# A change to a kernel

A Trainium2 kernel in Tile. Each change is traced through the code before it is run; then its result is given, and at the end why.

## The inputs

From the reference program:

~~~python
D_MODEL = 1024
BATCH = 1
SEQ = 2048
DEPTH = 1
DEC_BATCH = 1
DEC_SEQ = 512
PAST_LEN = 128
GRID_W = 64
Q_BLOCK = 128
ROPE_THETA = 10000.0
EPS = 1e-6
A_HEADS = 8
A_KV_HEADS = 2
A_HEAD_DIM = 64
A_WIDTH = A_HEADS * A_HEAD_DIM
B_HEADS = 8
B_NOPE = 64
B_ROPE = 32
B_V = 64
B_Q_RANK = 384
B_KV_RANK = 256
B_WIDTH = B_HEADS * B_V
IN_SIZES = (A_HEADS * A_HEAD_DIM, A_KV_HEADS * A_HEAD_DIM, A_KV_HEADS * A_HEAD_DIM, A_WIDTH,
            B_Q_RANK, B_KV_RANK, B_ROPE, B_WIDTH, D_MODEL, D_MODEL)
IN_WIDTH = sum(IN_SIZES)
kernel_name = 'hybrid_gqa_mla_encoder'
_drawn_inputs = setup_inputs
def setup_inputs(seed: int = 0) -> dict:
    key = jax.random.key(seed)
    ks = jax.random.split(key, 20)
    f32 = jnp.float32
    def nrm(k, shape, s):
        return jax.random.normal(k, shape, f32) * s
    def gain(k, d):
        return 1.0 + 0.02 * jax.random.normal(k, (DEPTH, d), f32)
    return {
        'x_prompt': jax.random.normal(ks[0], (BATCH, SEQ, D_MODEL), f32),
        'x_sample': jax.random.normal(ks[1], (DEC_BATCH, DEC_SEQ, D_MODEL), f32),
        'c_prompt': jax.random.normal(ks[2], (BATCH, D_MODEL), f32),
        'c_sample': jax.random.normal(ks[3], (DEC_BATCH, D_MODEL), f32),
        'ada_w': nrm(ks[4], (DEPTH, D_MODEL, 3 * D_MODEL), 0.2 * D_MODEL ** -0.5),
        'ada_b': nrm(ks[5], (DEPTH, 3 * D_MODEL), 0.02),
        'pre_norm_g': gain(ks[6], D_MODEL),
        'post_norm_g': gain(ks[7], D_MODEL),
        'w_in': nrm(ks[8], (DEPTH, D_MODEL, IN_WIDTH), D_MODEL ** -0.5),
        'a_q_norm_g': gain(ks[9], A_HEAD_DIM),
        'a_k_norm_g': gain(ks[10], A_HEAD_DIM),
        'b_q_norm_g': gain(ks[11], B_Q_RANK),
        'b_q_up': nrm(ks[12], (DEPTH, B_Q_RANK, B_HEADS * (B_NOPE + B_ROPE)), B_Q_RANK ** -0.5),
        'b_kv_norm_g': gain(ks[13], B_KV_RANK),
        'b_kv_up': nrm(ks[14], (DEPTH, B_KV_RANK, B_HEADS * (B_NOPE + B_V)), B_KV_RANK ** -0.5),
        'a_out': nrm(ks[15], (DEPTH, A_WIDTH, D_MODEL), A_WIDTH ** -0.5),
        'b_out': nrm(ks[16], (DEPTH, B_WIDTH, D_MODEL), B_WIDTH ** -0.5),
        'w_o': nrm(ks[17], (DEPTH, D_MODEL, D_MODEL), D_MODEL ** -0.5),
    }
def setup_inputs(seed=0):
    import zlib
    import numpy as np
    out = dict(_drawn_inputs(seed))
    spreads = {}
    factors = {'pre_norm_g': 8.0,
     'post_norm_g': 8.0,
     'a_q_norm_g': 8.0,
     'a_k_norm_g': 8.0,
     'b_q_norm_g': 8.0,
     'b_kv_norm_g': 8.0}
    for name, (base, spread) in spreads.items():
        noise = np.random.default_rng([zlib.crc32(name.encode()), seed]).standard_normal(out[name].shape)
        drawn = base * np.exp(spread * noise) if base else spread * noise
        out[name] = jnp.asarray(drawn.astype(out[name].dtype))
    for name, factor in factors.items():
        out[name] = (out[name] * factor).astype(out[name].dtype)
    return out
~~~

## The kernel

This version passes the check below. Parts that the changes do not touch are left out, as marked.

~~~python
import numpy as np
import concourse.bass as bass
import concourse.tile as tile
from concourse import mybir
from concourse.masks import make_identity
F32 = mybir.dt.float32
F32R = mybir.dt.float32r
AF = mybir.ActivationFunctionType
ALU = mybir.AluOpType
AX = mybir.AxisListType
PSUM = bass.MemoryType.PSUM
DRAM = bass.MemoryType.DRAM
P = 128
D = 1024
KD = D // P
NP_TOK = 2048
NS_TOK = 512
NTOK = NP_TOK + NS_TOK
CH = 512
NCH = NTOK // CH
EPS = 1e-6
SC_A = 64 ** -0.5
SC_B = 96 ** -0.5
C_AQ, C_AG, C_BQ, C_BKV, C_BG = 0, 768, 1280, 1664, 1952
def emit(tc, x_prompt, x_sample, c_prompt, c_sample, ada_w, ada_b, pre_g, post_g, w_in,
# ... lines 26 to 29 left out
    def nm(s):
        uid[0] += 1
        return f"{s}_{uid[0]}"
    def dma(out, in_):
        nc.sync.dma_start(out=out, in_=in_)
    def x_rows(t0, n):
        if t0 < NP_TOK:
            return x_prompt[0, t0:t0 + n, :]
        return x_sample[0, t0 - NP_TOK:t0 - NP_TOK + n, :]
    def y_rows(t0, n):
        if t0 < NP_TOK:
            return y_prompt[0, t0:t0 + n, :]
        return y_sample[0, t0 - NP_TOK:t0 - NP_TOK + n, :]
    def f32(ap):
        return ap.bitcast(F32)
    def split(src, h, l):
        nc.scalar.copy(out=h, in_=src)
        nc.vector.tensor_tensor(out=l, in0=src, in1=f32(h), op=ALU.subtract)
    def rstd(pool, ss, n, width):
        r = pool.tile([P, width], F32, tag="rs", name=nm("rs"), bufs=4)
        nc.gpsimd.tensor_scalar(out=r, in0=ss, scalar1=1.0 / n, scalar2=EPS, op0=ALU.mult, op1=ALU.add)
        r2 = pool.tile([P, width], F32, tag="rs2", name=nm("rs2"), bufs=4)
        nc.gpsimd.tensor_tensor(out=r2, in0=r, in1=mhalf[:, 0:width], op=ALU.pow)
        return r2
    def rope(pool, ps3, cc, ss, H, d, r, out3):
        hf = d // 2
        t1 = pool.tile([P, H, d], F32, tag="rp1", name=nm("rp1"), bufs=2)
        t2 = pool.tile([P, H, d], F32, tag="rp2", name=nm("rp2"), bufs=2)
        def bc(a, w):
            return a.unsqueeze(1).to_broadcast([P, H, w])
# ... lines 60 to 67 left out
    dram_cm = tc.tile_pool(name="dram", bufs=1, space=DRAM)
    const_cm = tc.tile_pool(name="const", bufs=1)
    with dram_cm as dram, const_cm as const:
        def dt(name, *shape):
            return dram.tile(list(shape), F32, name=name)
        aq_s = [dt(f"aq{s}", 4, P, NTOK) for s in "hl"]
        ak_s = [dt(f"ak{s}", P, NTOK) for s in "hl"]
        va_s = dt("va", NTOK, 2, P)
        lq_s = [dt(f"lq{s}", 3, P, NTOK) for s in "hl"]
        lk_s = [dt(f"lk{s}", 2, P, NTOK) for s in "hl"]
        kr_s = [dt(f"kr{s}", 32, NTOK) for s in "hl"]
        bqn_s = [dt(f"bqn{s}", 4, P, NTOK) for s in "hl"]
        bqr_s = [dt(f"bqr{s}", 256, NTOK) for s in "hl"]
        bkn_s = [dt(f"bkn{s}", 4, P, NTOK) for s in "hl"]
        vb_s = dt("vb", NTOK, 8, P)
        g_s = [dt("ga", 4, P, NTOK), dt("gb", 4, P, NTOK)]
        m_s = [dt("ma", 8, P, NTOK), dt("mb", 8, P, NTOK)]
        o_s = [dt("oa", 4, P, NTOK), dt("ob", 4, P, NTOK)]
        sums = [dt("sa", NCH, 2, 8, CH), dt("sb", NCH, 2, 8, CH)]
        rsum = [dt("ra", NCH, 8, CH), dt("rb", NCH, 8, CH)]
        tabs = dt("tabs", NP_TOK, 256)
        gp_s = dt("gps", 16, P)
        ident = const.tile([P, P], F32, name="ident")
        make_identity(nc, ident)
        mhalf = const.tile([P, 8], F32, name="mhalf")
        nc.gpsimd.memset(mhalf, -0.5)
        av = const.tile([P, 8, 2], F32, name="av")
        bv = const.tile([P, 8, 2], F32, name="bv")
        env = locals()
        h4 = in_proj(tc, nc, env)
        wt = attention(tc, nc, env, h4)
        tail(tc, nc, env, wt)
class Pool:
    def __init__(self, tc, name, side="left", space=None):
        kw = {"side": side} if space is None else {"space": space}
        self.cm = tc.tile_pool(name=name, bufs=1, reuse_waits="tile", **kw)
        self.pool = self.cm.__enter__()
    def tile(self, *a, **k):
        return self.pool.tile(*a, **k)
    def close(self):
        self.cm.__exit__(None, None, None)
class NS:
    def __init__(self, d):
        self.__dict__.update(d)
def in_proj(tc, nc, env):
    e = NS(env)
    dma, nm, split, rope, f32 = e.dma, e.nm, e.split, e.rope, e.f32
    ip = Pool(tc, "ip", "left")
    pp = Pool(tc, "ip_ps", space=PSUM)
    ha = Pool(tc, "ha", "right")
    xp = [Pool(tc, "xp", "right")]
    sp = [None]
    ada = Pool(tc, "ada", "right")
    def mm_bank():
        return pp.tile([P, CH], F32, tag="mm", name=nm("mm"), bufs=5)
    def tr_bank():
        return pp.tile([P, CH], F32, tag="tr", name=nm("tr"), bufs=3)
    xt = {}
    def load_x(c):
        tiles = []
        for tt in range(4):
            t = xp[0].tile([P, D], F32, tag="x", name=nm("x"), bufs=7)
            dma(t, e.x_rows(c * CH + tt * P, P))
            tiles.append(t)
        xt[c] = tiles
    vec = ip.tile([56, P], F32, name="vec")
    dma(vec[0:8, :], e.c_prompt[0].rearrange("(k p) -> k p", p=P))
# ... lines 135 to 140 left out
    vecT = ip.tile([P, 56], F32, name="vecT")
    nc.vector.tensor_copy(out=vecT, in_=vps[:, 0:56])
    cs = ip.tile([P, 16], F32, name="cs")
    nc.scalar.activation(out=cs, in_=vecT[:, 0:16], func=AF.Exp, scale=-1.0)
    nc.vector.tensor_scalar(out=cs, in0=cs, scalar1=1.0, scalar2=None, op0=ALU.add)
    nc.vector.reciprocal(out=cs, in_=cs)
    nc.vector.tensor_tensor(out=cs, in0=cs, in1=vecT[:, 0:16], op=ALU.mult)
    csv = cs.rearrange("p (g k) -> p k g", k=8)
    def ada_third(third, pool, tag, bufs):
        mps = [mm_bank() for _ in range(2)]
        for k in range(KD):
            w = pool.tile([P, D], F32, tag=tag, name=nm("wada"), bufs=bufs)
            dma(w, e.ada_w[0, k * P:(k + 1) * P, third * D:(third + 1) * D])
            for hf in range(2):
                nc.tensor.matmul(mps[hf][0:2, :], lhsT=csv[:, k, :], rhs=w[:, hf * CH:(hf + 1) * CH],
                                 start=(k == 0), stop=(k == KD - 1))
        row = pool.tile([2, D], F32, tag=tag, name=nm("mrow"), bufs=bufs)
        for hf in range(2):
            nc.vector.tensor_copy(out=row[:, hf * CH:(hf + 1) * CH], in_=mps[hf][0:2, :])
        ps = tr_bank()
        for f in range(8):
            nc.tensor.transpose(out=ps[:, 2 * f:2 * f + 2], in_=row[:, f * P:(f + 1) * P], identity=e.ident[0:2, 0:2])
        return ps[:, 0:16].rearrange("p (f g) -> p f g", g=2)
    def bvec(i):
        return vecT[:, i:i + 8].unsqueeze(2).to_broadcast([P, 8, 2])
    load_x(0)
    m1 = ada_third(1, ada, "ada", 8)
    nc.vector.tensor_tensor(out=e.av, in0=m1, in1=bvec(40), op=ALU.add)
    nc.vector.tensor_scalar(out=e.av, in0=e.av, scalar1=1.0, scalar2=None, op0=ALU.add)
    nc.vector.tensor_tensor(out=e.av, in0=e.av, in1=bvec(16), op=ALU.mult)
    m0 = ada_third(0, ada, "ada", 8)
    nc.vector.tensor_tensor(out=e.bv, in0=m0, in1=bvec(32), op=ALU.add)
    hts = {}
    def stat(c):
        if c not in xt:
            load_x(c)
        for t in xt[c]:
            ss = ip.tile([P, 2], F32, tag="ss2", name=nm("ss2"), bufs=4)
            for hf in range(2):
                junk = ip.tile([P, CH], F32, tag="junk", name=nm("junk"), bufs=1)
                nc.scalar.activation(out=junk, in_=t[:, hf * CH:(hf + 1) * CH], func=AF.Square,
                                     accum_out=ss[:, hf:hf + 1])
            nc.gpsimd.tensor_tensor(out=ss[:, 0:1], in0=ss[:, 0:1], in1=ss[:, 1:2], op=ALU.add)
            r = e.rstd(ip, ss[:, 0:1], D, 1)
            nc.vector.tensor_scalar(out=t, in0=t, scalar1=r, scalar2=None, op0=ALU.mult)
    def prep(c, first):
        g = 0 if c < 4 else 1
        tiles = xt.pop(c)
        pool = ha if first else ip
        hh = pool.tile([P, KD, CH], F32R, tag="hh", name=nm("hh"), bufs=1)
        hl = pool.tile([P, KD, CH], F32R, tag="hl", name=nm("hl"), bufs=1)
        for k in range(KD):
            ps = tr_bank()
            for tt in range(4):
                nc.tensor.transpose(out=ps[:, tt * P:(tt + 1) * P], in_=tiles[tt][:, k * P:(k + 1) * P],
                                    identity=e.ident)
            nc.scalar.activation(out=ps, in_=ps, func=AF.Identity, scale=e.av[:, k, g:g + 1],
# ... lines 198 to 200 left out
    def load_w(c0, n):
        out = []
        for kh in range(2):
            raw = ip.tile([P, 4, 384], F32, tag="wraw", name=nm("wraw"), bufs=2)
            dma(raw[:, :, 0:n], e.w_in[0, kh * 512:(kh + 1) * 512, c0:c0 + n].rearrange("(k p) n -> p k n", p=P))
            h = ip.tile([P, 4, 384], F32R, tag="wh", name=nm("wh"), bufs=4)
            l = ip.tile([P, 4, 384], F32R, tag="wl", name=nm("wl"), bufs=4)
            nc.scalar.copy(out=h[:, :, 0:n], in_=raw[:, :, 0:n])
            nc.gpsimd.tensor_tensor(out=l[:, :, 0:n], in0=raw[:, :, 0:n], in1=f32(h[:, :, 0:n]), op=ALU.subtract)
            out.append((h, l))
        return out
    gq = ip.tile([P, 64], F32, name="gq")
    gk = ip.tile([P, 64], F32, name="gk")
    dma(gq, e.aq_g[0].partition_broadcast(P))
    dma(gk, e.ak_g[0].partition_broadcast(P))
    gbq = ip.tile([P, 384], F32, name="gbq")
    gbk = ip.tile([P, 256], F32, name="gbk")
    dma(gbq, e.bq_g[0].partition_broadcast(P))
    dma(gbk, e.bkv_g[0].partition_broadcast(P))
    def make_tables():
        for c in range(4):
            ta = sp[0].tile([P, 4, P], F32, tag="rot", name=nm("ta"), bufs=6)
            dma(ta, e.tab_a[c * CH:(c + 1) * CH, :].rearrange("(t p) d -> p t d", p=P))
            tb = sp[0].tile([P, 4, 256], F32, tag="tab", name=nm("tb"), bufs=2)
            def gb(g, a, b):
                return g[:, a:b].unsqueeze(1).to_broadcast([P, 4, b - a])
# ... lines 227 to 232 left out
    def tm_mm(w, n, c, tt):
        ps = mm_bank()
        hh, hl = hts[c]
        i = 0
        for k in range(KD):
            wh, wl = (a[:, k % 4, 0:n] for a in w[k // 4])
            a = hh[:, k, tt * P:(tt + 1) * P]
            b = hl[:, k, tt * P:(tt + 1) * P]
            for lt, rt in ((a, wh), (a, wl), (b, wh)):
                nc.tensor.matmul(ps[:, 0:n], lhsT=lt, rhs=rt, start=(i == 0), stop=(i == 23))
                i += 1
        return ps
    def heads_stat(ps, H):
        sq = sp[0].tile([P, 384], F32, tag="sq", name=nm("sq"), bufs=2)
        nc.scalar.activation(out=sq[:, 0:H * 64], in_=ps[:, 0:H * 64], func=AF.Square)
        ss = sp[0].tile([P, 8], F32, tag="ss8", name=nm("ss8"), bufs=2)
        nc.vector.tensor_reduce(out=ss[:, 0:H], in_=sq[:, 0:H * 64].rearrange("p (h d) -> p h d", d=64),
                                axis=AX.X, op=ALU.add)
        return e.rstd(sp[0], ss[:, 0:H], 64, H)
    def rot_tile():
        return sp[0].tile([P, 384], F32, tag="rot", name=nm("rot"), bufs=6)
    def to_fm(tiles, c0, m, dst):
        ps = tr_bank()
        for tt in range(4):
            nc.tensor.transpose(out=ps[0:m, tt * P:(tt + 1) * P], in_=tiles[tt][:, c0:c0 + m], identity=e.ident)
        h = sp[0].tile([P, CH], F32R, tag="oh", name=nm("oh"), bufs=2)
        l = sp[0].tile([P, CH], F32R, tag="ol", name=nm("ol"), bufs=2)
        split(ps[0:m, :], h[0:m, :], l[0:m, :])
        dma(dst[0], f32(h[0:m, :]))
        dma(dst[1], f32(l[0:m, :]))
    tab = {}
    def tok0(c):
        return (c % 4) * CH
    def heads3(ap, d):
        return ap.rearrange("p (h d) -> p h d", d=d)
    def proc_a1(w, c):
        tb = sp[0].tile([P, 4, 256], F32, tag="tab", name=nm("tab"), bufs=2)
        dma(tb, e.tabs[tok0(c):tok0(c) + CH, :].rearrange("(t p) d -> p t d", p=P))
        tab[c] = tb
        tiles = []
# ... lines 273 to 280 left out
    def proc_a2(w, c):
        tb = tab.pop(c)
        tiles = []
        for tt in range(4):
# ... lines 285 to 291 left out
            v = sp[0].tile([P, 2, 2, 64], F32R, tag="va", name=nm("va"), bufs=2)
# ... lines 293 to 298 left out
    def lat_norm(ps, n, gain, out):
        sq = sp[0].tile([P, 384], F32, tag="sq", name=nm("sq"), bufs=2)
        ss = sp[0].tile([P, 1], F32, tag="ss1", name=nm("ss1"), bufs=4)
        nc.scalar.activation(out=sq[:, 0:n], in_=ps[:, 0:n], func=AF.Square, accum_out=ss)
        r = e.rstd(sp[0], ss, n, 1)
        nc.vector.scalar_tensor_tensor(out=out, in0=ps[:, 0:n], scalar=r, in1=gain, op0=ALU.mult, op1=ALU.mult)
    def proc_b1(w, c):
        tiles = []
        for tt in range(4):
            ps = tm_mm(w, 384, c, tt)
            o = rot_tile()
            lat_norm(ps, 384, gbq, o)
            tiles.append(o)
        for k in range(3):
            to_fm(tiles, k * P, P, [s[k, :, c * CH:(c + 1) * CH] for s in e.lq_s])
    def proc_b2(w, c):
        tb = sp[0].tile([P, 4, 64], F32, tag="tbb", name=nm("tbb"), bufs=2)
        dma(tb, e.tab_b[tok0(c):tok0(c) + CH, :].rearrange("(t p) d -> p t d", p=P))
        tiles = []
# ... lines 318 to 327 left out
    def gate_group(c0, n):
        def proc(w, c):
            for f in range(n // P):
                ps = mm_bank()
                for _ in gate_mm(nc, ps, hts[c], lambda k: [a[:, k % 4, f * P:(f + 1) * P] for a in w[k // 4]]):
                    pass
                g = ip.tile([P, CH], F32, tag="gt", name=nm("gt"), bufs=3)
                nc.scalar.activation(out=g, in_=ps, func=AF.Sigmoid)
                dst, silu = gate_dst(e, c0 + f * P)
                if silu:
                    nc.vector.tensor_tensor(out=g, in0=ps, in1=g, op=ALU.mult)
                dma(dst[:, c * CH:(c + 1) * CH], g)
                yield
        return proc
    def gate_vec():
        m2 = ada_third(2, xp[0], "x", 7)
        gpf = ip.tile([P, 2, 8], F32, name="gpf")
        nc.vector.tensor_tensor(out=gpf.rearrange("p g f -> p f g"), in0=m2, in1=bvec(48), op=ALU.add)
        nc.vector.tensor_tensor(out=gpf, in0=gpf, in1=vecT[:, 24:32].unsqueeze(1).to_broadcast([P, 2, 8]),
                                op=ALU.mult)
        gps = tr_bank()
        nc.tensor.transpose(out=gps[0:16, 0:P], in_=gpf.rearrange("p g f -> p (g f)"), identity=e.ident)
        gpr = ip.tile([16, P], F32, name="gpr")
        nc.vector.tensor_copy(out=gpr, in_=gps[0:16, 0:P])
        dma(e.gp_s, gpr)
# ... lines 353 to 356 left out
    sets = [(0, 1), (2, 3), (4,)]
# ... lines 358 to 363 left out
    stat(0)
    prep(0, True)
    ada.close()
    sp[0] = Pool(tc, "sp", "right")
    make_tables()
    up = ups = None
    for n, (si, kind, g) in enumerate(todo):
        w = loaded.pop(n)
        cset = sets[si]
        if n == 0:
            stat(1)
        if n + 1 < len(todo):
            loaded[n + 1] = load_w(*todo[n + 1][2][:2])
        last = n + 1 < len(todo) and todo[n + 1][0] != si
        for ci, c in enumerate(cset):
            if n == 0 and ci == 1:
                prep(1, False)
            if kind == "tm":
                g[2](w, c)
            else:
                for _ in gate_group(*g)(w, c):
                    if ups is not None:
                        next(ups, None)
                        if next(ups, None) is None:
                            ups = None
                            up.close()
                            xp[0] = Pool(tc, "xp", "right")
                            sp[0] = Pool(tc, "sp", "right")
                            for cn in sets[si + 1]:
                                stat(cn)
            if last and ci < len(sets[si + 1]):
                prep(sets[si + 1][ci], ci == 0)
        if kind == "tm" and g is tm_groups[-1]:
            if si == 0:
                gate_vec()
            sp[0].close()
            xp[0].close()
            if si < len(sets) - 1:
                up = Pool(tc, "up", "right")
                ups = up_proj(tc, nc, e, up, mm_bank, cset)
    ip.close()
    fl = Pool(tc, "fl", "right")
    cur = [mm_bank]
    filler = late_gates(nc, e, fl, lambda: cur[0](), hts[4])
    up = Pool(tc, "up", "right")
    for _ in up_proj(tc, nc, e, up, mm_bank, sets[-1]):
        for _ in range(12):
            next(filler)
    up.close()
    pp.close()
    return ha, fl, filler, cur
def gate_dst(e, col):
    if col < C_BG:
        return e.g_s[0][(col - C_AG) // P], True
    if col < C_BG + 512:
        return e.g_s[1][(col - C_BG) // P], True
    j = (col - C_BG - 512) // P
    return e.m_s[j // 8][j % 8], False
def gate_mm(nc, ps, ht, w):
    hh, hl = ht
    i = 0
    for k in range(KD):
        wh, wl = w(k)
        for lt, rt in ((wh, hh), (wh, hl), (wl, hh)):
            nc.tensor.matmul(ps, lhsT=lt, rhs=rt[:, k, :], start=(i == 0), stop=(i == 23))
            i += 1
            yield True
def late_gates(nc, e, fl, bank, ht):
    c = NCH - 1
    cols = [C_AG + i * P for i in range(4)] + [C_BG + i * P for i in range(20)]
    def load(col):
        raw = fl.tile([P, KD, P], F32, tag="raw", name=e.nm("raw"), bufs=1)
        e.dma(raw, e.w_in[0, :, col:col + P].rearrange("(k p) n -> p k n", p=P))
        h = fl.tile([P, KD, P], F32R, tag="h", name=e.nm("fh"), bufs=2)
        l = fl.tile([P, KD, P], F32R, tag="l", name=e.nm("fl"), bufs=2)
        nc.scalar.copy(out=h, in_=raw)
        nc.gpsimd.tensor_tensor(out=l, in0=raw, in1=e.f32(h), op=ALU.subtract)
        return h, l
    nxt = load(cols[0])
    for i, col in enumerate(cols):
        h, l = nxt
        if i + 1 < len(cols):
            nxt = load(cols[i + 1])
        ps = bank()
        for n, _ in enumerate(gate_mm(nc, ps, ht, lambda k: (h[:, k, :], l[:, k, :]))):
            if n == 23:
                g = fl.tile([P, CH], F32, tag="g", name=e.nm("fg"), bufs=1)
                nc.scalar.copy(out=g, in_=ps)
                e.dma(gate_dst(e, col)[0][:, c * CH:(c + 1) * CH], g)
            yield True
def up_proj(tc, nc, e, up, bank, chunks):
    dma, nm, split, rope, f32 = e.dma, e.nm, e.split, e.rope, e.f32
    wq_n = [up.tile([P, 3, CH], F32R, name=nm(f"wqn{s}")) for s in "hl"]
    wq_r = [up.tile([P, 3, 256], F32R, name=nm(f"wqr{s}")) for s in "hl"]
    wk_n = [up.tile([P, 2, CH], F32R, name=nm(f"wkn{s}")) for s in "hl"]
    wk_v = [up.tile([P, 2, CH], F32R, name=nm(f"wkv{s}")) for s in "hl"]
    for k in range(2):
        raw = up.tile([P, 1024], F32, tag="lath", name=nm("uraw"), bufs=1)
# ... lines 462 to 466 left out
    for k in range(3):
        raw = up.tile([P, 768], F32, tag="latl", name=nm("uraw"), bufs=1)
        dma(raw, e.b_q_up[0, k * P:(k + 1) * P, :])
        rv = raw.rearrange("p (h e) -> p h e", e=96)
        for dst, a, b in ((wq_n, 0, 64), (wq_r, 64, 96)):
            d0, d1 = (t[:, k, :].rearrange("p (h d) -> p h d", h=8) for t in dst)
            split(rv[:, :, a:b], d0, d1)
    def mm3(ps, nk, st, mv):
        i = 0
        for k in range(nk):
            for a, b in ((0, 0), (0, 1), (1, 0)):
                nc.tensor.matmul(ps, lhsT=st(a, k), rhs=mv(b, k), start=(i == 0), stop=(i == 3 * nk - 1))
                i += 1
    def out_fm(ps, dst):
        h = up.tile([P, CH], F32R, tag="uh", name=nm("uh"), bufs=2)
        l = up.tile([P, CH], F32R, tag="ul", name=nm("ul"), bufs=2)
        split(ps, h, l)
        dma(dst[0], f32(h))
        dma(dst[1], f32(l))
    def latents(src, nk, sl):
        t = [up.tile([P, nk, CH], F32R, tag=f"lat{s}", name=nm("lat"), bufs=1) for s in "hl"]
        for s in range(2):
            dma(f32(t[s]), src[s][:, :, sl].rearrange("k p t -> p k t"))
        return t
    for c in chunks:
        sl = slice(c * CH, (c + 1) * CH)
        lk = latents(e.lk_s, 2, sl)
        for hp in range(4):
            fs = slice(hp * P, (hp + 1) * P)
            ps = bank()
            mm3(ps, 2, lambda a, k: wk_n[a][:, k, fs], lambda b, k: lk[b][:, k, :])
            out_fm(ps, [s[hp, :, sl] for s in e.bkn_s])
            yield True
        for tt in range(4):
            ts = slice(tt * P, (tt + 1) * P)
            ps = bank()
            mm3(ps, 2, lambda a, k: lk[a][:, k, ts], lambda b, k: wk_v[b][:, k, :])
            v = up.tile([P, 8, 2, 64], F32R, tag="uv", name=nm("uv"), bufs=1)
            split(ps.rearrange("p (h d) -> p h d", d=64), v[:, :, 0, :], v[:, :, 1, :])
            a = c * CH + tt * P
            dma(e.vb_s[a:a + P], f32(v).rearrange("p h s d -> p h (s d)"))
            yield True
        lq = latents(e.lq_s, 3, sl)
        for hp in range(4):
            fs = slice(hp * P, (hp + 1) * P)
            ps = bank()
            mm3(ps, 3, lambda a, k: wq_n[a][:, k, fs], lambda b, k: lq[b][:, k, :])
            out_fm(ps, [s[hp, :, sl] for s in e.bqn_s])
            yield True
        tb = up.tile([P, 4, 64], F32, tag="utb", name=nm("utb"), bufs=1)
        t0 = (c % 4) * CH
        dma(tb, e.tab_b[t0:t0 + CH, :].rearrange("(t p) d -> p t d", p=P))
        rts = []
        for tt in range(4):
            ts = slice(tt * P, (tt + 1) * P)
            ps = bank()
            mm3(ps[:, 0:256], 3, lambda a, k: lq[a][:, k, ts], lambda b, k: wq_r[b][:, k, :])
            rt = up.tile([P, 256], F32, tag="urt", name=nm("urt"), bufs=4)
            rope(up, ps[:, 0:256].rearrange("p (h d) -> p h d", d=32), tb[:, tt, 0:32], tb[:, tt, 32:64],
                 8, 32, None, rt.rearrange("p (h d) -> p h d", d=32))
            rts.append(rt)
            yield True
        for q in range(2):
            ps = bank()
            for tt in range(4):
                nc.tensor.transpose(out=ps[:, tt * P:(tt + 1) * P], in_=rts[tt][:, q * P:(q + 1) * P],
                                    identity=e.ident)
            out_fm(ps, [s[q * P:(q + 1) * P, sl] for s in e.bqr_s])
            yield True
class Job:
    pass
LEAD = 5
BACK = 2
def attention(tc, nc, env, h4):
    e = NS(env)
    dma, nm, f32 = e.dma, e.nm, e.f32
    ha, fl, filler, cur = h4
    with tc.tile_pool(name="at", bufs=1, side="left", reuse_waits="tile") as at, \
            tc.tile_pool(name="at_ps", bufs=1, space=PSUM, reuse_waits="tile") as pp:
        def pv_bank():
            return pp.tile([P, CH], F32, tag="pv", name=nm("pv"), bufs=3)
        def mp_bank():
            return pp.tile([P, CH], F32, tag="mp", name=nm("mp"), bufs=2)
        cur[0] = pv_bank
        onesr = at.tile([P, 64], F32R, name="onesr")
        nc.vector.memset(f32(onesr), 1.0)
        k3a = at.tile([P, NTOK], F32R, name="k3a")
        nc.vector.memset(f32(k3a), 0.0)
        nc.vector.memset(f32(k3a[64:65, :]), 1.0)
        k3s = [k3a[:, 0:NP_TOK], k3a[:, NP_TOK:NTOK]]
        qzs = []
        for i in range(3):
            qz = at.tile([P, CH], F32R, name=f"qz{i}")
            nc.vector.memset(f32(qz), 0.0)
            qzs.append(qz)
        vts = [[], []]
        for smp, n, m in ((0, 16, 2), (1, 4, 2)):
            for i in range(m):
                v = at.tile([P, n, 192], F32R, name=f"vt{smp}{i}")
                nc.vector.memset(f32(v[:, :, 0:64]), 1.0)
                vts[smp].append(v)
        kcur = {"n": [0, 0]}
        def load_k(br, kv, smp):
            key = (br, kv, smp)
            if key in kcur:
                return kcur[key]
            t0, n = (NP_TOK, NS_TOK) if smp else (0, NP_TOK)
            nk = n // P
            sl = slice(t0, t0 + n)
            k1 = at.tile([P, n], F32R, tag=f"k1{smp}", name=nm("k1"), bufs=2)
            k2 = at.tile([P, n], F32R, tag=f"k2{smp}", name=nm("k2"), bufs=2)
            vt = vts[smp][kcur["n"][smp] % len(vts[smp])]
            kcur["n"][smp] += 1
            rows = slice(64 * (kv % 2), 64 * (kv % 2) + 64)
            if br == 0:
                nc.vector.memset(f32(k2[64:128, 0:n]), 0.0)
                nc.vector.memset(f32(k2[64:65, 0:n]), 1.0)
                for s in range(2):
                    dma(f32(k1[64 * s:64 * s + 64, :]), e.ak_s[s][rows, sl])
                dma(f32(k2[0:64, :]), e.ak_s[0][rows, sl])
                vsrc = e.va_s[sl, kv, :]
            else:
                for s in range(2):
                    dma(f32(k1[64 * s:64 * s + 64, :]), e.bkn_s[s][kv // 2, rows, sl])
                dma(f32(k2[0:64, :]), e.bkn_s[0][kv // 2, rows, sl])
                for s in range(2):
                    dma(f32(k2[64 + 32 * s:96 + 32 * s, :]), e.kr_s[s][:, sl])
                vsrc = e.vb_s[sl, kv, :]
            dma(f32(vt[:, :, 64:192]), vsrc.rearrange("(t p) d -> p t d", p=P))
            if br == 1 and ("k3", smp) not in kcur:
                dma(f32(k3s[smp][0:32, :]), e.kr_s[0][:, sl])
                kcur["k3", smp] = True
            kcur[key] = (k1, k2, vt)
            return kcur[key]
        def keys(br, h, c):
            return load_k(br, h // 4 if br == 0 else h, int(c == 4))
        def q_src(br, h, c):
            sl = slice(c * CH, (c + 1) * CH)
            rows = slice(64 * (h % 2), 64 * (h % 2) + 64)
            return [s[h // 2, rows, sl] for s in (e.aq_s if br == 0 else e.bqn_s)], \
                [s[32 * h:32 * h + 32, sl] for s in e.bqr_s]
        def start(i, br, h, c):
            j = Job()
            j.br, j.h, j.c = br, h, c
            smp = int(c == 4)
            j.nk = (NS_TOK if smp else NP_TOK) // P
            j.nc = j.nk // 4
            j.k1, j.k2, j.vt = keys(br, h, c)
            j.k3 = k3s[smp]
            qn, qr = q_src(br, h, c)
            j.qz = qzs[i % 3]
            j.qm = at.tile([P, CH], F32R, tag="qm", name=nm("qm"), bufs=4)
            if br == 0:
                dma(f32(j.qm), qn[0].partition_broadcast(2))
                j.km = j.k1
                j.scale = SC_A
            else:
                dma(f32(j.qm[0:64, :]), qn[0])
                dma(f32(j.qm[64:128, :]), qr[0].partition_broadcast(2))
                j.km = j.k2
                j.scale = SC_B
            j.mx = at.tile([P, 4, 4], F32, tag="mx", name=nm("mx"), bufs=3)
            return j
        def start_main(i, br, h, c):
# ... lines 631 to 635 left out
            q1 = at.tile([P, CH], F32R, tag="q1", name=nm("q1"), bufs=2)
            q2 = at.tile([P, CH], F32R, tag="q2", name=nm("q2"), bufs=2)
            dma(f32(q1), qn[0].partition_broadcast(2))
            dma(f32(q2[0:64, :]), qn[1])
            dma(f32(q2[64:128, :]), qr[0].partition_broadcast(2))
            dma(f32(qz[0:32, :]), qr[1])
            return lambda j, ks: ((j.k1[:, ks], q1), (j.k2[:, ks], q2), (j.k3[:, ks], qz))
        def max_stream(specs, jobs):
            for i, sp in enumerate(specs):
                j = start(i, *sp)
                jobs.append(j)
                for qt in range(4):
                    for kc in range(j.nc):
                        ps = mp_bank()
                        nc.tensor.matmul(ps, lhsT=j.qm[:, qt * P:(qt + 1) * P], rhs=j.km[:, kc * CH:(kc + 1) * CH],
                                         start=True, stop=True)
                        nc.vector.tensor_reduce(out=j.mx[:, qt, kc:kc + 1], in_=ps, axis=AX.X, op=ALU.max)
                        if (qt, kc) != (3, j.nc - 1):
                            yield True
                if j.nc > 1:
                    m = at.tile([P, 4], F32, tag="m1", name=nm("m1"), bufs=2)
                    nc.vector.tensor_reduce(out=m, in_=j.mx, axis=AX.X, op=ALU.max)
                else:
                    m = j.mx[:, :, 0]
                def row(j=j, m=m):
                    ps = mp_bank()
                    for qt in range(4):
                        nc.tensor.transpose(out=ps[0:1, qt * P:(qt + 1) * P], in_=m[:, qt:qt + 1], identity=e.ident)
                    nc.scalar.mul(out=j.qz[64:65, :], in_=ps[0:1, :], mul=-1.0)
                later(2, row)
                yield True
        def scores(j, kt):
            ks = slice(kt * P, (kt + 1) * P)
            if kt == 0:
                j.acc = at.tile([P, 2, CH], F32, tag="acc", name=nm("acc"), bufs=2)
                j.hs, j.ls = [], []
            st = pp.tile([P, CH], F32, tag="st", name=nm("st"), bufs=3)
            ps = j.passes(j, ks)
            for i, (a, b) in enumerate(ps):
                nc.tensor.matmul(st, lhsT=a, rhs=b, start=(i == 0), stop=(i == len(ps) - 1))
            if kt % 2 == 0:
                j.hs.append(at.tile([P, 2, CH], F32R, tag="ph", name=nm("ph"), bufs=4))
            h = j.hs[-1][:, kt % 2, :]
            nc.scalar.activation(out=h, in_=st, func=AF.Exp, scale=j.scale)
            nc.scalar.activation(out=st, in_=st, func=AF.Exp, scale=j.scale)
            l = at.tile([P, CH], F32R, tag="pl", name=nm("pl"), bufs=4)
            nc.vector.tensor_tensor(out=l, in0=st, in1=f32(h), op=ALU.subtract)
            j.ls.append(l)
            if kt % 2 == 1 and kt > 1:
                nc.gpsimd.tensor_tensor(out=j.acc, in0=f32(j.hs[0]) if kt == 3 else j.acc, in1=f32(j.hs[-1]),
                                        op=ALU.add)
        def values(j, kt):
            if kt == 0:
                j.X = pv_bank()
                j.Y = pv_bank()
            a, b = kt == 0, kt == j.nk - 1
            nc.tensor.matmul(j.X, lhsT=j.vt[:, kt, 64:192], rhs=j.hs[kt // 2][:, kt % 2, :], start=a, stop=b)
            nc.tensor.matmul(j.Y, lhsT=j.vt[:, kt, 0:128], rhs=j.ls[kt], start=a, stop=b)
            if b:
                finish(j)
        def finish(j):
            acc = j.acc
            xs = at.tile([P, CH], F32, tag="xs", name=nm("xs"), bufs=1)
            ys = at.tile([P, CH], F32, tag="ys", name=nm("ys"), bufs=2)
            nc.scalar.copy(out=xs, in_=j.X)
            nc.scalar.copy(out=ys, in_=j.Y)
            s = at.tile([64, CH], F32, tag="s", name=nm("s"), bufs=1)
# ... lines 703 to 706 left out
            ah = at.tile([P, CH], F32R, tag="ah", name=nm("ah"), bufs=1)
            al = at.tile([P, CH], F32R, tag="al", name=nm("al"), bufs=1)
            nc.scalar.copy(out=ah, in_=acc[:, 0, :])
            nc.gpsimd.tensor_tensor(out=al, in0=acc[:, 0, :], in1=f32(ah), op=ALU.subtract)
            def sums():
                Z = mp_bank()
# ... lines 713 to 718 left out
                if j.h == 7:
                    rr = at.tile([P, 2, 32], F32, tag="rr", name=nm("rr"), bufs=2)
                    dma(rr, sm.rearrange("s h (i q) -> (h i) s q", q=32))
                    nc.gpsimd.tensor_tensor(out=rr[:, 0, :], in0=rr[:, 0, :], in1=rr[:, 1, :], op=ALU.add)
                    nc.vector.reciprocal(out=rr[:, 0, :], in_=rr[:, 0, :])
                    dma(e.rsum[j.br][j.c].rearrange("h (i q) -> (h i) q", q=32), rr[:, 0, :])
            later(6, sums)
        specs = [(br, h, c) for br in range(2) for h in range(8) for c in range(5)]
        nks = [NS_TOK // P if sp[2] == 4 else NP_TOK // P for sp in specs] + [0]
        jobs = []
        clock = [0]
        queue = []
        def later(steps, f):
            queue.append((clock[0] + steps, f))
        def due(last=False):
            while queue and (last or queue[0][0] <= clock[0]):
                queue.pop(0)[1]()
        stream = max_stream(specs, jobs)
        done = [0]
        def advance(to):
            while done[0] < to and next(stream, None) is not None:
                done[0] += 1
        steps = [(i, kt) for i, n in enumerate(nks[:-1]) for kt in range(n)]
        wt = None
        with tc.manual_schedule(engines={mybir.EngineType.PE}):
            advance(nks[0] + LEAD)
            due(True)
            passes = {0: start_main(0, *specs[0])}
            for g in range(len(steps) + BACK):
                clock[0] = g
                if g < len(steps):
                    i, kt = steps[g]
                    if kt == 0:
                        for k in range(i + 1, min(i + 4, len(specs))):
                            keys(*specs[k])
                        if i + 1 < len(specs):
                            passes[i + 1] = start_main(i + 1, *specs[i + 1])
                        jobs[i].passes = passes.pop(i)
                        if specs[i][0] == 1 and wt is None:
                            for _ in filler:
                                pass
                            fl.close()
                            ha.close()
                            wt = Pool(tc, "wt", "right")
                            wa = load_ab(nc, e, wt, wt, e.a_out, "wa")
                    scores(jobs[i], kt)
                advance(nks[0] + LEAD + g + 1)
                due()
                if g < len(steps) and specs[i][0] == 0:
                    next(filler, None)
                if g >= BACK:
                    i, kt = steps[g - BACK]
                    values(jobs[i], kt)
            due(True)
    return wt, wa
def load_ab(nc, e, pool, rawpool, src, name):
    w = [pool.tile([P, 4, D], F32R, name=f"{name}{s}") for s in "hl"]
    for k in range(4):
        load_split(nc, e, rawpool, w, src, k)
    return w
def load_split(nc, e, pool, dst, src, k):
    raw = pool.tile([P, D], F32, tag="raw", name=e.nm("raw"), bufs=2)
    e.dma(raw, src[0, k * P:(k + 1) * P, :])
    nc.scalar.copy(out=dst[0][:, k, :], in_=raw)
    nc.gpsimd.tensor_tensor(out=dst[1][:, k, :], in0=raw, in1=e.f32(dst[0][:, k, :]), op=ALU.subtract)
def tail(tc, nc, env, wt_):
    e = NS(env)
    dma, nm, split, f32 = e.dma, e.nm, e.split, e.f32
    T = 256
    wt, wa = wt_
    with tc.tile_pool(name="tl", bufs=1, side="left", reuse_waits="tile") as tl, \
            tc.tile_pool(name="tl_ps", bufs=1, space=PSUM, reuse_waits="tile") as pp:
        wab = [wa, load_ab(nc, e, tl, wt, e.b_out, "wb")]
        wo = [tl.tile([P, KD, D], F32R, name=f"wo{s}") for s in "hl"]
        for k in range(KD):
            load_split(nc, e, wt, wo, e.w_o, k)
        def load(t0):
            sl = slice(t0, t0 + T)
            out = []
            for br in range(2):
                o = tl.tile([P, 4, T], F32, tag="o", name=nm("o"), bufs=2)
                gt = tl.tile([P, 4, T], F32, tag="g", name=nm("g"), bufs=1)
                rt = tl.tile([P, 4, T], F32, tag="rt", name=nm("rt"), bufs=1)
# ... lines 802 to 808 left out
                if t0 >= NP_TOK:
                    sg = tl.tile([P, 4, T], F32, tag="rt", name=nm("sg"), bufs=1)
# ... lines 811 to 817 left out
        for t0 in range(0, NTOK, T):
            sl = slice(t0, t0 + T)
            if t0 in (0, NP_TOK):
                gp = tl.tile([P, D], F32, tag="gp", name=nm("gp"), bufs=1)
# ... lines 822 to 824 left out
            for br in range(2):
                h = tl.tile([P, 4, T], F32R, tag=f"yh{br}", name=nm("yh"), bufs=1)
                l = tl.tile([P, 4, T], F32R, tag=f"yl{br}", name=nm("yl"), bufs=1)
# ... lines 828 to 831 left out
            mh = tl.tile([P, KD, T], F32R, tag="mh", name=nm("mh"), bufs=1)
            ml = tl.tile([P, KD, T], F32R, tag="ml", name=nm("ml"), bufs=1)
            for d in range(KD):
                mt = tl.tile([P, 2, T], F32, tag="mt", name=nm("mt"), bufs=3)
# ... lines 836 to 839 left out
                ps = pp.tile([P, 2, T], F32, tag="ab", name=nm("ab"), bufs=3)
# ... lines 841 to 851 left out
            for tt in range(T // P):
                xt = tl.tile([P, D], F32, tag="x", name=nm("x"), bufs=2)
                dma(xt, e.x_rows(t0 + tt * P, P))
                ts = slice(tt * P, (tt + 1) * P)
                ss = tl.tile([P, 2], F32, tag="ss", name=nm("ss"), bufs=2)
                zs = []
                for hf in range(2):
                    fs = slice(hf * CH, (hf + 1) * CH)
                    z = pp.tile([P, CH], F32, tag="z", name=nm("z"), bufs=4)
# ... lines 861 to 865 left out
                    junk = tl.tile([P, CH], F32, tag="t", name=nm("junk"), bufs=2)
                    nc.scalar.activation(out=junk, in_=z, func=AF.Square, accum_out=ss[:, hf:hf + 1])
                    zs.append(z)
                sm = tl.tile([P, 1], F32, tag="sm", name=nm("sm"), bufs=2)
                nc.gpsimd.tensor_tensor(out=sm, in0=ss[:, 0:1], in1=ss[:, 1:2], op=ALU.add)
                r = e.rstd(tl, sm, D, 1)
                for hf in range(2):
                    fs = slice(hf * CH, (hf + 1) * CH)
                    t = tl.tile([P, CH], F32, tag="t", name=nm("t"), bufs=2)
# ... lines 875 to 878 left out
_INS = ['x_prompt', 'x_sample', 'c_prompt', 'c_sample', 'ada_w', 'ada_b', 'pre_norm_g', 'post_norm_g', 'w_in',
        'a_q_norm_g', 'a_k_norm_g', 'b_q_norm_g', 'b_q_up', 'b_kv_norm_g', 'b_kv_up', 'a_out', 'b_out', 'w_o']
_OUTS = [((1, NP_TOK, D), 'float32'), ((1, NS_TOK, D), 'float32')]
def rope_table(n, d):
    pos = np.arange(n)
    row = (pos // 64).astype(np.float32)
    col = (pos % 64).astype(np.float32)
    da = d // 2
    inv = np.float32(10000.0) ** (-np.arange(0, da, 2, dtype=np.float32) / np.float32(da))
    inv = inv.astype(np.float32)
    ang = np.concatenate([row[:, None] * inv, col[:, None] * inv], axis=-1)
    c, s = np.cos(ang), np.sin(ang)
    return np.ascontiguousarray(np.concatenate([c, c, -s, s], axis=-1).astype(np.float32))
def kernel(**inputs):
# ... lines 893 to 896 left out
    for name in _INS:
        a = np.ascontiguousarray(inputs[name])
        arrays[f"in_{name}"] = a
        args.append(nc.dram_tensor(f"in_{name}", a.shape, mybir.dt.from_np(a.dtype), kind="ExternalInput").ap())
    for name, d in (("tab_a", 64), ("tab_b", 32)):
        a = rope_table(NP_TOK, d)
        arrays[name] = a
        args.append(nc.dram_tensor(name, a.shape, mybir.dt.from_np(a.dtype), kind="ExternalInput").ap())
    for i, (shape, dtype) in enumerate(_OUTS):
        args.append(nc.dram_tensor(f"out_{i}", shape, mybir.dt.from_np(np.dtype(dtype)), kind="ExternalOutput").ap())
# ... lines 907 to 911 left out
~~~

## The check

Each version is built for the chip and then run in the instruction-level simulator with its race detector on. The run must end, and the outputs must be finite and agree with the reference within bounds. A version can fail by a data race, a semaphore race, a deadlock, NaN or inf, wrong values, a read of memory that it has not written, or a refusal by the build. The simulator fills memory that was never written with NaN and refuses most reads of bytes that still belong to an earlier tile. Tile gives a tile its slot at its first write; tiles of one tag take their slots in the order in which the code first writes them, while other ready work may be reordered; a deadlock over slots is found when the kernel is built.

## Change 1, to the kernel above

~~~diff
--- before.py
+++ after.py
@@ -106,6 +106,10 @@
         return self.pool.tile(*a, **k)
     def close(self):
         self.cm.__exit__(None, None, None)
+UP_LAG = 8
+UP_FILL = 96
+LEAD = 7
+BACK = 3
 class NS:
     def __init__(self, d):
         self.__dict__.update(d)
@@ -164,11 +168,11 @@
     def bvec(i):
         return vecT[:, i:i + 8].unsqueeze(2).to_broadcast([P, 8, 2])
     load_x(0)
-    m1 = ada_third(1, ada, "ada", 8)
+    m1 = ada_third(1, ada, "ada", 10)
     nc.vector.tensor_tensor(out=e.av, in0=m1, in1=bvec(40), op=ALU.add)
     nc.vector.tensor_scalar(out=e.av, in0=e.av, scalar1=1.0, scalar2=None, op0=ALU.add)
     nc.vector.tensor_tensor(out=e.av, in0=e.av, in1=bvec(16), op=ALU.mult)
-    m0 = ada_third(0, ada, "ada", 8)
+    m0 = ada_third(0, ada, "ada", 10)
     nc.vector.tensor_tensor(out=e.bv, in0=m0, in1=bvec(32), op=ALU.add)
     hts = {}
     def stat(c):
@@ -382,7 +386,8 @@
                 g[2](w, c)
             else:
                 for _ in gate_group(*g)(w, c):
-                    if ups is not None:
+                    tiles += 1
+                    if ups is not None and tiles > UP_LAG:
                         next(ups, None)
                         if next(ups, None) is None:
                             ups = None
@@ -401,17 +406,24 @@
             if si < len(sets) - 1:
                 up = Pool(tc, "up", "right")
                 ups = up_proj(tc, nc, e, up, mm_bank, cset)
+                next(ups)
+                tiles = 0
     ip.close()
     fl = Pool(tc, "fl", "right")
     cur = [mm_bank]
     filler = late_gates(nc, e, fl, lambda: cur[0](), hts[4])
     up = Pool(tc, "up", "right")
-    for _ in up_proj(tc, nc, e, up, mm_bank, sets[-1]):
-        for _ in range(12):
+    ups = up_proj(tc, nc, e, up, mm_bank, sets[-1])
+    next(ups)
+    def rest():
+        for _ in range(UP_FILL):
             next(filler)
-    up.close()
-    pp.close()
-    return ha, fl, filler, cur
+        for _ in ups:
+            for _ in range(8):
+                next(filler)
+        up.close()
+        pp.close()
+    return ha, fl, filler, cur, rest
 def gate_dst(e, col):
     if col < C_BG:
         return e.g_s[0][(col - C_AG) // P], True
@@ -491,6 +503,8 @@
     for c in chunks:
         sl = slice(c * CH, (c + 1) * CH)
         lk = latents(e.lk_s, 2, sl)
+        if c == chunks[0]:
+            yield True
         for hp in range(4):
             fs = slice(hp * P, (hp + 1) * P)
             ps = bank()
@@ -535,12 +549,64 @@
             yield True
 class Job:
     pass
-LEAD = 5
-BACK = 2
 def attention(tc, nc, env, h4):
     e = NS(env)
     dma, nm, f32 = e.dma, e.nm, e.f32
-    ha, fl, filler, cur = h4
+    ha, fl, filler, cur, rest = h4
+    kp = Pool(tc, "kp", "left")
+    kv = [[], []]
+    for i in range(2):
+        kv[0].append([kp.tile([P, NP_TOK], F32R, name=f"k{s}{i}") for s in (1, 2)]
+                     + [kp.tile([P, NP_TOK // P, 192], F32R, name=f"vt{i}")])
+    kv[1].append([kp.tile([P, NS_TOK], F32R, name=f"sk{s}") for s in (1, 2)]
+                 + [kp.tile([P, NS_TOK // P, 192], F32R, name="svt")])
+    for k1, k2, vt in kv[0] + kv[1]:
+        nc.vector.memset(f32(k2[64:128, :]), 0.0)
+        nc.vector.memset(f32(k2[64:65, :]), 1.0)
+        nc.vector.memset(f32(vt[:, :, 0:64]), 1.0)
+    k3s = []
+    for n in (NP_TOK, NS_TOK):
+        k3 = kp.tile([P, n], F32R, name="k3")
+        nc.gpsimd.memset(f32(k3), 0.0)
+        nc.gpsimd.memset(f32(k3[64:65, :]), 1.0)
+        k3s.append(k3)
+    qzs = []
+    for i in range(3):
+        qz = kp.tile([P, CH], F32R, name=f"qz{i}")
+        nc.vector.memset(f32(qz), 0.0)
+        qzs.append(qz)
+    onesr = kp.tile([P, 64], F32R, name="onesr")
+    nc.vector.memset(f32(onesr), 1.0)
+    kcur = {"n": [0, 0]}
+    def load_k(br, kvh, smp):
+        key = (br, kvh, smp)
+        if key in kcur:
+            return kcur[key]
+        t0, n = (NP_TOK, NS_TOK) if smp else (0, NP_TOK)
+        sl = slice(t0, t0 + n)
+        k1, k2, vt = kv[smp][kcur["n"][smp] % len(kv[smp])]
+        kcur["n"][smp] += 1
+        rows = slice(64 * (kvh % 2), 64 * (kvh % 2) + 64)
+        if br == 0:
+            for s in range(2):
+                dma(f32(k1[64 * s:64 * s + 64, :]), e.ak_s[s][rows, sl])
+            dma(f32(k2[0:64, :]), e.ak_s[0][rows, sl])
+            vsrc = e.va_s[sl, kvh, :]
+        else:
+            for s in range(2):
+                dma(f32(k1[64 * s:64 * s + 64, :]), e.bkn_s[s][kvh // 2, rows, sl])
+            dma(f32(k2[0:64, :]), e.bkn_s[0][kvh // 2, rows, sl])
+            for s in range(2):
+                dma(f32(k2[64 + 32 * s:96 + 32 * s, :]), e.kr_s[s][:, sl])
+            vsrc = e.vb_s[sl, kvh, :]
+        dma(f32(vt[:, :, 64:192]), vsrc.rearrange("(t p) d -> p t d", p=P))
+        if br == 1 and ("k3", smp) not in kcur:
+            dma(f32(k3s[smp][0:32, :]), e.kr_s[0][:, sl])
+            kcur["k3", smp] = True
+        kcur[key] = (k1, k2, vt)
+        return kcur[key]
+    load_k(0, 0, 0)
+    rest()
     with tc.tile_pool(name="at", bufs=1, side="left", reuse_waits="tile") as at, \
             tc.tile_pool(name="at_ps", bufs=1, space=PSUM, reuse_waits="tile") as pp:
         def pv_bank():
@@ -548,56 +614,6 @@
         def mp_bank():
             return pp.tile([P, CH], F32, tag="mp", name=nm("mp"), bufs=2)
         cur[0] = pv_bank
-        onesr = at.tile([P, 64], F32R, name="onesr")
-        nc.vector.memset(f32(onesr), 1.0)
-        k3a = at.tile([P, NTOK], F32R, name="k3a")
-        nc.vector.memset(f32(k3a), 0.0)
-        nc.vector.memset(f32(k3a[64:65, :]), 1.0)
-        k3s = [k3a[:, 0:NP_TOK], k3a[:, NP_TOK:NTOK]]
-        qzs = []
-        for i in range(3):
-            qz = at.tile([P, CH], F32R, name=f"qz{i}")
-            nc.vector.memset(f32(qz), 0.0)
-            qzs.append(qz)
-        vts = [[], []]
-        for smp, n, m in ((0, 16, 2), (1, 4, 2)):
-            for i in range(m):
-                v = at.tile([P, n, 192], F32R, name=f"vt{smp}{i}")
-                nc.vector.memset(f32(v[:, :, 0:64]), 1.0)
-                vts[smp].append(v)
-        kcur = {"n": [0, 0]}
-        def load_k(br, kv, smp):
-            key = (br, kv, smp)
-            if key in kcur:
-                return kcur[key]
-            t0, n = (NP_TOK, NS_TOK) if smp else (0, NP_TOK)
-            nk = n // P
-            sl = slice(t0, t0 + n)
-            k1 = at.tile([P, n], F32R, tag=f"k1{smp}", name=nm("k1"), bufs=2)
-            k2 = at.tile([P, n], F32R, tag=f"k2{smp}", name=nm("k2"), bufs=2)
-            vt = vts[smp][kcur["n"][smp] % len(vts[smp])]
-            kcur["n"][smp] += 1
-            rows = slice(64 * (kv % 2), 64 * (kv % 2) + 64)
-            if br == 0:
-                nc.vector.memset(f32(k2[64:128, 0:n]), 0.0)
-                nc.vector.memset(f32(k2[64:65, 0:n]), 1.0)
-                for s in range(2):
-                    dma(f32(k1[64 * s:64 * s + 64, :]), e.ak_s[s][rows, sl])
-                dma(f32(k2[0:64, :]), e.ak_s[0][rows, sl])
-                vsrc = e.va_s[sl, kv, :]
-            else:
-                for s in range(2):
-                    dma(f32(k1[64 * s:64 * s + 64, :]), e.bkn_s[s][kv // 2, rows, sl])
-                dma(f32(k2[0:64, :]), e.bkn_s[0][kv // 2, rows, sl])
-                for s in range(2):
-                    dma(f32(k2[64 + 32 * s:96 + 32 * s, :]), e.kr_s[s][:, sl])
-                vsrc = e.vb_s[sl, kv, :]
-            dma(f32(vt[:, :, 64:192]), vsrc.rearrange("(t p) d -> p t d", p=P))
-            if br == 1 and ("k3", smp) not in kcur:
-                dma(f32(k3s[smp][0:32, :]), e.kr_s[0][:, sl])
-                kcur["k3", smp] = True
-            kcur[key] = (k1, k2, vt)
-            return kcur[key]
         def keys(br, h, c):
             return load_k(br, h // 4 if br == 0 else h, int(c == 4))
         def q_src(br, h, c):
@@ -659,9 +675,10 @@
                     m = j.mx[:, :, 0]
                 def row(j=j, m=m):
                     ps = mp_bank()
-                    for qt in range(4):
-                        nc.tensor.transpose(out=ps[0:1, qt * P:(qt + 1) * P], in_=m[:, qt:qt + 1], identity=e.ident)
-                    nc.scalar.mul(out=j.qz[64:65, :], in_=ps[0:1, :], mul=-1.0)
+                    nc.tensor.transpose(out=ps[0:4, 0:P], in_=m, identity=e.ident)
+                    mr = at.tile([4, P], F32R, tag="mr", name=nm("mr"), bufs=2)
+                    nc.scalar.mul(out=mr, in_=ps[0:4, 0:P], mul=-1.0)
+                    dma(f32(j.qz[64:65, :]), f32(mr))
                 later(2, row)
                 yield True
         def scores(j, kt):
@@ -674,11 +691,11 @@
             for i, (a, b) in enumerate(ps):
                 nc.tensor.matmul(st, lhsT=a, rhs=b, start=(i == 0), stop=(i == len(ps) - 1))
             if kt % 2 == 0:
-                j.hs.append(at.tile([P, 2, CH], F32R, tag="ph", name=nm("ph"), bufs=4))
+                j.hs.append(at.tile([P, 2, CH], F32R, tag="ph", name=nm("ph"), bufs=5))
             h = j.hs[-1][:, kt % 2, :]
             nc.scalar.activation(out=h, in_=st, func=AF.Exp, scale=j.scale)
             nc.scalar.activation(out=st, in_=st, func=AF.Exp, scale=j.scale)
-            l = at.tile([P, CH], F32R, tag="pl", name=nm("pl"), bufs=4)
+            l = at.tile([P, CH], F32R, tag="pl", name=nm("pl"), bufs=5)
             nc.vector.tensor_tensor(out=l, in0=st, in1=f32(h), op=ALU.subtract)
             j.ls.append(l)
             if kt % 2 == 1 and kt > 1:
@@ -740,6 +757,9 @@
                 done[0] += 1
         steps = [(i, kt) for i, n in enumerate(nks[:-1]) for kt in range(n)]
         wt = None
+        n_a = sum(1 for i, _ in steps if specs[i][0] == 0)
+        left = 24 * KD * 3 - UP_FILL - 8 * 18
+        used = 0
         with tc.manual_schedule(engines={mybir.EngineType.PE}):
             advance(nks[0] + LEAD)
             due(True)
@@ -764,12 +784,14 @@
                     scores(jobs[i], kt)
                 advance(nks[0] + LEAD + g + 1)
                 due()
-                if g < len(steps) and specs[i][0] == 0:
+                while used < left and used * n_a < left * (g + 1):
                     next(filler, None)
+                    used += 1
                 if g >= BACK:
                     i, kt = steps[g - BACK]
                     values(jobs[i], kt)
             due(True)
+    kp.close()
     return wt, wa
 def load_ab(nc, e, pool, rawpool, src, name):
     w = [pool.tile([P, 4, D], F32R, name=f"{name}{s}") for s in "hl"]
~~~

### Trace

1. Hunks in order.
- Constants `UP_LAG`, `UP_FILL`, `LEAD` 5→7 and `BACK` 2→3 are set above `NS`; the old pair is deleted.
- `ada_third(...)` takes tag `"ada"` with 10 slots instead of 8.
- The gate loop counts `tiles` and holds `ups` back until `tiles > UP_LAG`. `next(ups)` runs once when `up` opens.
- The last `up_proj` moves into the closure `rest()`, with 96 filler calls first and 8 per step.
- `up_proj` gets an extra yield after the first `latents`.
- `attention` opens the left pool `kp` with K, V, `k3`, `qz` and `onesr`. It rewrites `load_k`, calls `load_k(0, 0, 0)`, then `rest()`. The old `at` versions go.
- `row()` becomes one transpose, a scaled copy to `mr` [4,128], and a DMA to `qz[64:65]`.
- `ph` and `pl` go from 4 to 5 slots.
- The filler is spread by `used`/`left`, and `kp.close()` is added.

2. Is `LEAD`/`BACK` still defined for `attention`? Both are module globals, set before any call. Closed.

3. Does `ada` at 10 × 4096 = 40960 bytes fit? It is closed before `sp` opens at the same place with `ip`, `ha` and `xp` also open. `sp` holds rot 6×2048 = 12288, tab 8192, sq 3072, oh 4096, ol 4096, va 2048, tbb 2048, which is 35840. The `rp1`/`rp2` slots add 6144 if H = 6 in the 384-wide A group, giving 41984. The rope call lines are left out, so H is likely rather than shown. Later, `up` stands in the place of `sp`+`xp`, at 68608 bytes against `xp` 28672 + `ada` 40960 = 69632, only 1 KiB less. The growth therefore probably fits.

4. Is `tiles` bound before `tiles += 1`? `tiles = 0` runs at the last tm group of a set. Gate groups follow it if `todo` lists tm groups first; that list is left out, but the passing code's `ups` logic implies the same order. After the last set no gates run in this loop.

5. Does `ups` end before `prep` of the next set? A chunk yields 4+4+4+4+2 = 18, so two give 36, plus the new one, which is consumed at once. After 8 tiles, each tile takes two. Tiles 9 to 26 take 36, and tile 27 meets the end, closes `up` and runs `stat`. A set has 24 columns × 2 chunks = 48 tiles, and the last group holds at most 3 × 2 of them, so `prep` comes after tile 42. Closed.

6. Filler arithmetic: `late_gates` yields 24 columns × 24 = 576. `rest` takes 96 + 18×8 = 240, exactly 10 columns, so the last `mm_bank` tile has its copy before `pp.close()`. Column 11 asks `cur[0]()` after it becomes `pv_bank`. The remainder is 576 − 240 = 336 = `left`. At g = n_a − 1 the test reaches 336, before the drain at branch 1. The counts agree.

7. Space while `kp` and `up` are both open. Right: ha 32768, fl 4096+8192+8192+2048 = 22528, up 68608; 123904 in all. Left `kp`: two sets of 8192+8192+12288 = 57344; sample 2048+2048+3072 = 7168; k3 at most 8192+2048 = 10240; qz 6144; onesr 256; total at most 81152. The sum is at most 205056 bytes plus under 1 KiB of constants, against about 208 KiB = 212992 by the Trainium skill's SBUF page. It fits. `ip` is closed by then, and `hts[4]` sits in `ha`, since that `prep` had `first` true.

8. Who writes each new `kp` tile, and under which tag? The K tiles are named `k10`, `k20`, `k11`, `k21`, then `sk1`, `sk2`, `vt0`, `vt1`, `svt`, `qz0..2`, `onesr`: all distinct. The loop
`for n in (NP_TOK, NS_TOK): k3 = kp.tile([P, n], F32R, name="k3")`
gives two tiles one name, without a tag. `Pool` opens its pool with `bufs=1`. What tag does an untagged tile take? In the passing code, `qz = at.tile([P, CH], F32R, name=f"qz{i}")` made three tiles from one variable, all live together, in a `bufs=1` pool. So a given name, not the variable, separates the tags. Through `Pool.tile` there is no variable to take a tag from either. Two tiles named `"k3"` then share one tag with one slot, sized for 2048 columns.

9. Can the one slot serve both? The first `k3` is memset, then appended to `k3s[0]`. The second is memset next: `nc.gpsimd.memset(f32(k3), 0.0)`. That first write needs the slot, which is free only after every accessor of the first tile.
- Accessors of `k3s[0]`: `(j.k3[:, ks], qz)` in `scores` for every job with c in 0..3, through head 7 of branch 1, and the DMA of `kr_s` into it.
- Accessors of `k3s[1]`: the same matmul for jobs with c == 4, the first being job 4.
- PE order is fixed by `manual_schedule`: job 4 comes before jobs 5 to 8, which read `k3s[0]` again.
So the second memset waits for job 78's matmuls (last c = 3), these stand behind job 4's matmuls, and job 4 waits for the second memset. The circle is closed, whatever the engines' timing.

10. Could the old code have needed this care too? It had one `k3a` of NTOK columns, sliced twice, so the question did not arise. If the builder instead rejects a repeated name, the failure would be a refusal; the printed code wraps repeated names in `nm(...)`, which fits either reading.

11. Remaining places. Does `load_k` overwrite K too soon? Head h of branch 1 fetches from job 5h−3, using the set of head h−2; the sole sample set is last used about five jobs before refill. Tile orders both by access. Branch 0 needs `k2[64:128]` zero with row 64 one; that memset is done once, and `kr` overwrites it only for branch 1, after the last use of that set in branch 0. Closed.

12. `row()`: `ps[0:4, 0:P]` from `m` [128,4] is a legal transpose into PSUM; ScalarE reads it and writes `mr`; the DMA moves 512 values from [4,128] to [1,512] in qt order. Unequal shapes already occur in `dma(f32(j.qm), qn[0].partition_broadcast(2))`. Row 64 holds the memset value until then, and the DMA is tracked. Closed.

13. `BACK` = 3 with `pl` at 5: at most three are alive when a fourth is written. `ph` covers two steps each, so five suffice. Closed.

14. Ranking: the two `"k3"` tiles on one slot give a wait circle on every schedule, found when the kernel is built. Second is a refusal over the duplicate name. Third is the tight `ada`/`sp` space. The forecast is a deadlock over slots.

Verdict before the run: it deadlocks (chance of passing: 10 in 100).

### Result

The version deadlocked.

~~~text
DeadlockException: Deadlock detected!
Tile k3_9181 (needed by I-9182, InstMemset from kernel.py::570) is waiting for a slot of tag 'k3' (without tag= or offset=, a tile's tag is its name) of pool 'kp' (bufs=1); all of that tag's slots are held by k3_9178.
Tile raw_6886_27937 (needed by I-27938, InstDMACopy from kernel.py::34) is waiting for a slot of tag 'raw' of pool 'wt' (bufs=2); all of that tag's slots are held by raw_6884_27929, raw_6885_27933.
Tile qm_4894_20664 (needed by I-20665, InstDMACopy from kernel.py::34) is waiting for a slot of tag 'qm' of pool 'at' (bufs=4); all of that tag's slots are held by qm_4649_19774, qm_4732_20063, qm_4804_20331, qm_4876_20599.
Tile q1_4685_19893 (needed by I-19895, InstDMACopy from kernel.py::34) is waiting for a slot of tag 'q1' of pool 'at' (bufs=2); all of that tag's slots are held by q1_4589_19554, q1_4661_19816.
Tile q2_4686_19894 (needed by I-19896, InstDMACopy from kernel.py::34) is waiting for a slot of tag 'q2' of pool 'at' (bufs=2); all of that tag's slots are held by q2_4590_19555, q2_4662_19817.
If the tiles on a line above must be live at the same time, raise bufs= for their tag or give some of them another tag.
  line 929, in kernel: with tile.TileContext(nc, schedule_with_timeline_sim=True) as tc:
~~~

## Trying a fix

Steps 8 and 9 found this: the message's `k3_9181`, needed by `I-9182`, an `InstMemset`, waits on tag `k3` of pool `kp` (`bufs=1`), held by `k3_9178`. Two tiles live together need two tags; a distinct name for each supplies them. No other printed `kp` name repeats.

~~~diff
--- before.py
+++ after.py
@@ -567,5 +567,5 @@
     k3s = []
     for n in (NP_TOK, NS_TOK):
-        k3 = kp.tile([P, n], F32R, name="k3")
+        k3 = kp.tile([P, n], F32R, name=nm("k3"))
         nc.gpsimd.memset(f32(k3), 0.0)
         nc.gpsimd.memset(f32(k3[64:65, :]), 1.0)
~~~

Each `k3` tile gets a tag and slot of its own, which opens the circle; the other waits listed should follow from it. Space becomes 8192 + 2048 bytes, the 10240 that step 7 counted. The main risk is hidden by the deadlock: the two `nc.gpsimd.memset` calls start at partitions 0 and 64, so different Q7 cores write partition 64, and a race may show if nothing orders them. Passing remains likelier. Chance of passing: 66 in 100.

The patched version passed the check.

The run bears out the cause: with two names the build finds its order and the check passes, so the other waits listed were followers. The patch cures the fault; it adds no order and gives up no part of the change. Two tags are not the only remedy, as "need two tags" has it: what the two tiles need is two slots, and the message also offers a larger `bufs=` for the shared tag. The race named in the forecast did not show, though the patched version was not run on a chip. The other hunks passed together; no run tested one alone.

## Why change 1 failed

The message states the deciding rule: without `tag=` or `offset=`, a tile's tag is its name. `Pool` opens its pool with `bufs=1`, so a name repeated without a `bufs=` of its own gives two tiles one slot.

The passing kernel was protected by one tile, `k3a` of NTOK columns, sliced twice. The build stops while instructions are being ordered, so no program exists.

The trace in hindsight. The forecast was right and by the real cause: step 8 found the shared tag, step 9 closed the circle. Step 9's jobs 4 to 8 rest on left-out lines of `start_main`, since the printed `return` with `(j.k3[:, ks], qz)` is likely that of branch 1. Jobs 44 and 45 close the same circle there.

Step 11 counts from the first job of branch 1, job 40, in "Head h of branch 1 fetches from job 5h−3": `range(i + 1, min(i + 4, len(specs)))` reaches three jobs ahead, so head h, at job 40+5h, is fetched from job 37+5h. Its conclusion survives, since the set of head h−2 was last used at job 33+5h. Step 11 is false in "about five jobs before refill": the sample set, used by job 39+5h, is refilled for job 44+5h from job 41+5h, two jobs later; the ordering by access still covers it. Step 12's "Row 64 holds the memset value until then" is true only of the first three jobs, since `qzs[i % 3]` later holds the row of job i−3.

The result settles step 8's inference about untagged names and step 10's doubt: a repeated name is accepted and, without `tag=` or `offset=`, shares a tag, which with `bufs=1` has one slot. The second fault named, refusal for the duplicate name, does not exist. Steps 3, 4 and 5 rested partly on left-out lines (rope, `todo`); the patched version keeps those hunks and passes.

To carry over. When one line makes several tiles, as in a loop, check that those that must be live together have a slot each, by a name or tag of their own or by enough `bufs=` for the tag they share; follow the second tile's first write against the last use of the first.
